# A change to a kernel

A Trainium2 kernel in Tile. Each change is traced through the code before it is run; then its result is given, and at the end why.

## The inputs

From the reference program:

~~~python
D_MODEL = 1024
BATCH = 1
SEQ = 256
DEPTH = 1
CTX_LEN = 256
GRID_W = 64
N_HEADS = 8
HEAD_DIM = 64
D_ATTN = N_HEADS * 2 * HEAD_DIM
D_HYENA = D_MODEL
SHORT_CONV = 3
FILTER_EMB = 33
FILTER_ORDER = 64
DECAY_TARGET = 1e-2
FAST_DECAY_PCT = 0.3
SLOW_DECAY_PCT = 1.5
D_FF = 2816
ROPE_THETA = 10000.0
Q_BLOCK = 128
N_MOD = 9
N_PROJ = 3 * D_HYENA + 3 * D_ATTN + 2 * D_MODEL
SPLITS = (3 * D_HYENA, 3 * D_HYENA + D_ATTN, 3 * D_HYENA + 2 * D_ATTN, 3 * D_HYENA + 3 * D_ATTN)
EPS = 1e-6
RWKV_HEAD = 64
RWKV_HEADS = 8
RWKV_DIM = RWKV_HEADS * RWKV_HEAD
W_LORA = 64
A_LORA = 64
G_LORA = 128
DECAY_SCALE = math.exp(-0.5)
LNX_EPS = 64e-5
ATT_HEADS = 8
ATT_KV_HEADS = 2
ATT_HEAD = 64
ATT_DIM = ATT_HEADS * ATT_HEAD
KV_DIM = ATT_KV_HEADS * ATT_HEAD
WINDOW = 128
BLOCK = 128
NEG_INF = -1e30
N_EXPERTS = 16
CAPACITY_FACTOR = 2
EXPERT_FF = 1024
NORM_EPS = 1e-6
RWKV_COLS = 3 * RWKV_DIM + G_LORA + 2 * W_LORA + 2 * A_LORA
_drawn_inputs = setup_inputs
def setup_inputs(seed=0):
    out = dict(first_inputs(seed))
    for name, value in second_inputs(seed + 1).items():
        if name != "x":
            out[name + "_2"] = value
    return out
def setup_inputs(seed=0):
    import zlib
    import numpy as np
    out = dict(_drawn_inputs(seed))
    spreads = {}
    factors = {'norm_g': 3.218,
     'hy_conv_b': 47.46,
     'filt_b1': 5.152,
     'filt_b2': 4.894,
     'filt_b3': 3.166,
     'filt_freq': 8.0,
     'lambda_q1': 5.025,
     'lambda_k1': 7.134,
     'subln_g': 92.349,
     'w_up_f_2': 3.54,
     'w_up_b_2': 3.886,
     'k_k_2': 200.0,
     'ln_x_b_2': 7.825,
     'attn_sink_2': 14.864,
     'a_up_f_2': 2.703,
     'a_up_b_2': 2.935,
     'k_a_2': 3.783,
     'ln_x_w_2': 2.955}
    for name, (base, spread) in spreads.items():
        noise = np.random.default_rng([zlib.crc32(name.encode()), seed]).standard_normal(out[name].shape)
        drawn = base * np.exp(spread * noise) if base else spread * noise
        out[name] = jnp.asarray(drawn.astype(out[name].dtype))
    for name, factor in factors.items():
        out[name] = (out[name] * factor).astype(out[name].dtype)
    return out
~~~

## The kernel

This version passes the check below. Parts that the changes do not touch are left out, as marked.

~~~python
import itertools
import math
from contextlib import ExitStack
import numpy as np
import concourse.bass as bass
import concourse.tile as tile
from concourse import mybir
F32 = mybir.dt.float32
F32R = mybir.dt.float32r
BF16 = mybir.dt.bfloat16
U32 = mybir.dt.uint32
I32 = mybir.dt.int32
AF = mybir.ActivationFunctionType
ALU = mybir.AluOpType
AX = mybir.AxisListType
PSUM = bass.MemoryType.PSUM
T = 256
D = 1024
KT = 8
# ... lines 20 to 22 left out
TWO_PI_HI = 6.28125
TWO_PI_LO = 2.0 * math.pi - 6.28125
ROUND = 12582912.0
DECAY = math.exp(-0.5)
RAW, RAW2 = 27, 14
DIAG = 2
EARLY = 2
WEAVE = 4, 2, 1
NORM = 3
SQJ = 1
START = 9
# ... lines 34 to 40 stand in the diff
_PV = [
    ("c", 8), ("c_ctx", 8), ("b_ada", 72), ("norm_g", 48), ("hy_conv_w", 72), ("hy_conv_b", 24),
    ("hy_bias", 8), ("subln_g", 1), ("norm_mix_g_2", 8), ("mu_prev_2", 15), ("mu_next_2", 15),
    ("a0_f_2", 4), ("a0_b_2", 4), ("k_k_2", 4), ("k_a_2", 4), ("r_k_2", 4), ("ln_x_w_2", 4), ("ln_x_b_2", 4),
    ("norm_ffn_g_2", 8),
]
_PVO = {}
_n = 0
for _name, _w in _PV:
    _PVO[_name] = _n
# ... lines 51 to 54 left out
        self.tiles = tiles
    def __getitem__(self, i):
        return self.tiles[i[1]][i[0], i[2]]
class Net:
    def __init__(self, tc, A, out):
        self.tc, self.nc, self.A, self.out = tc, tc.nc, A, out
        self.es = ExitStack()
        self.cst = self.pool("cst", 1, side="left")
        self.psum_pool("ps1", mm=3, at=3, aux=2)
# ... lines 64 to 66 left out
        self.ident = self.cst.tile([128, 128], F32, name="ident")
        nc.scalar.dma_start(out=self.ident, in_=A["ident"])
# ... lines 69 to 71 left out
        self.eps = self.cst.tile([128, 1], F32, name="eps")
        nc.vector.memset(self.eps, EPS)
    def pool(self, name, bufs, space=None, side=None, es=None):
# ... lines 75 to 80 left out
    def psum_pool(self, name, **banks):
        if hasattr(self, "psx"):
            self.psx.close()
        self.psx = ExitStack()
        self.banks = banks
        self.ps = self.pool(name, 1, space=PSUM, es=self.psx)
    def pt(self, tag, shape):
        return self.ps.tile(shape, F32, name=tag, tag=tag, bufs=self.banks[tag])
    def p(self, name, i=0, n=1):
        o = _PVO[name] + i
        return self.pv[:, o:o + n]
    def mm(self, shape):
        return self.pt("mm", shape)
    def at(self, shape):
        return self.pt("at", shape)
    def aux(self, shape):
        return self.pt("aux" if "aux" in self.banks else "a0", shape)
# ... lines 98 to 103 left out
    def weights(self, src, ring=False):
        nc = self.nc
        kt, cols = src.shape[1:]
        raw = self.raw_tile() if ring else self.wp.tile([128, kt, cols], F32, name="raw", tag="raw", bufs=self.n_raw)
        nc.sync.dma_start(out=raw, in_=src)
# ... lines 109 to 111 left out
        for k in range(0, kt, n):
            self.split(raw[:, k:k + n], hi[:, k:k + n], lo[:, k:k + n])
        return hi, lo
    def split(self, src, hi, lo, eng=None):
        self.high = self.nc.scalar.copy(out=hi, in_=src)
        self.low = (eng or self.nc.vector).tensor_tensor(out=lo, in0=src, in1=hi.bitcast(F32), op=ALU.subtract)
    def mm3(self, ps, w, x, first, last):
        nc = self.nc
        nc.tensor.matmul(out=ps, lhsT=w[0], rhs=x[0], start=first, stop=False)
        nc.tensor.matmul(out=ps, lhsT=w[0], rhs=x[1], start=False, stop=False)
        nc.tensor.matmul(out=ps, lhsT=w[1], rhs=x[0], start=False, stop=last)
    def gemm(self, *args, **kw):
        for _ in self.gemm_steps(*args, **kw):
            pass
    def gemm_steps(self, src, x, n, consume, c0=0, c1=None, steps=1, ring=False):
        i = 0
        for c in range(c0, src.shape[0] if c1 is None else c1):
            hi, lo = self.weights(src[c], ring)
            kt, w = src.shape[2:]
            for m in range(w // 128):
                ps = self.mm([128, n])
                s = slice(m * 128, m * 128 + 128)
# ... lines 134 to 141 left out
    def run(steps):
        for _ in steps:
            pass
    @staticmethod
    def weave(main, side, per=1):
        for _ in main:
            for _ in range(per):
                next(side, None)
    def square_sum(self, x, out, table=False):
        nc = self.nc
        junk = self.wk.tile([128, 512], BF16, name="sqj", tag="sqj", bufs=SQJ)
        nc.scalar.activation(out=junk[:, 0:x.shape[-1]], in_=x, func=AF.Square, accum_out=out)
        if table:
            nc.scalar.activation(out=self.junk, in_=junk[:, 0:1], func=AF.Sqrt)
    def rstd(self, parts):
        nc = self.nc
        r = self.wk.tile([128, 1], F32, name="rstd", tag="rstd", bufs=6)
        if parts.shape[-1] > 1:
            nc.vector.tensor_reduce(out=r, in_=parts, axis=AX.X, op=ALU.add)
            parts = r
        nc.scalar.activation(out=r, in_=parts, func=AF.Sqrt, scale=1.0 / D, bias=self.eps)
        nc.vector.reciprocal(out=r, in_=r)
        return r
    def stats(self, n=1):
        return [self.wk.tile([128, 4], F32, name="stat", tag="stat", bufs=18) for _ in range(n)]
    def diagonal(self, col, pool=None):
        d = (pool or self.wk).tile([128, 128], F32, name="diag", tag="diag", bufs=4 if pool else DIAG)
        self.dins = self.nc.vector.tensor_scalar(out=d, in0=self.ident, scalar1=col, scalar2=None, op0=ALU.mult).ins
        return d
    def row(self, a, pool, tag, blocks):
        nc = self.nc
        part = self.wk.tile([128, 2, 8], F32R, name="rparts", tag="rparts")
        nc.vector.tensor_copy(out=part[:, 0], in_=a)
        nc.vector.tensor_tensor(out=part[:, 1], in0=a, in1=part[:, 0].bitcast(F32), op=ALU.subtract)
        ps = self.aux([16, 128])
        nc.tensor.transpose(out=ps, in_=part.bitcast(F32).rearrange("p a j -> p (a j)"), identity=self.ident)
        out = []
        for n in range(2):
# ... lines 180 to 184 left out
            out.append(pool.tile([128, 512], F32, name="row", tag=tag, bufs=2))
            nc.scalar.copy(out=out[n], in_=po)
        return out
    def turned(self, ps, s, k, diag):
        for tt, d in enumerate(diag):
            self.nc.tensor.matmul(out=ps[:, tt * 128:tt * 128 + 128], lhsT=s[tt][:, k * 128:k * 128 + 128], rhs=d, start=True, stop=True)
    def ada_start(self):
        nc = self.nc
        self.sc = self.wk.tile([128, 8, 2], F32, name="sc")
        for v, nm in enumerate(("c", "c_ctx")):
            nc.scalar.activation(out=self.sc[:, :, v], in_=self.p(nm, 0, 8), func=AF.Silu)
# ... lines 196 to 201 left out
        nc.vector.tensor_tensor(out=self.blocks, in0=self.ident[0:16, 0:8], in1=self.ident[0:16, 8:16], op=ALU.add)
    def ada_raw(self, chunk, q, half, pool, bufs):
        raw = pool.tile([128, 4, 256], F32, name="araw", tag="araw", bufs=bufs)
        self.nc.sync.dma_start(out=raw, in_=self.A["w_ada"][chunk * 4 + q, :, half * 4:half * 4 + 4, :])
        return raw
    def ada_pe(self, chunk, q, pool):
        nc = self.nc
        ps = self.at([2, 256])
        for half in range(2):
            raw = self.ada_raw(chunk, q, half, pool, 10)
# ... lines 212 to 214 left out
        row = pool.tile([2, 256], F32, name="arow", tag="arow", bufs=2)
# ... lines 216 to 222 left out
    def ada_steps(self, items, pool, bufs=2):
        nc = self.nc
        late = []
        def finish(chunk, q, accs):
            for v, acc in enumerate(accs):
                ps = self.aux([128, 2])
                for m in range(2):
                    nc.tensor.matmul(out=ps[:, m:m + 1], lhsT=acc[:, m * 128:m * 128 + 128], rhs=self.ones[:, 0:1],
                                     start=True, stop=True)
                o = chunk * 8 + q * 2
                nc.vector.tensor_tensor(out=self.mods[:, o:o + 2, v], in0=ps, in1=self.p("b_ada", o, 2), op=ALU.add)
        for chunk, q, nv in items:
            accs = [pool.tile([128, 256], F32, name="acc", tag="acc", bufs=4) for _ in range(nv)]
            for half in range(2):
                raw = self.ada_raw(chunk, q, half, pool, bufs)
# ... lines 238 to 252 left out
        for v, nm in enumerate(("c", "c_ctx")):
            self.nc.sync.dma_start(out=self.scr[v], in_=self.A[nm][0:1].partition_broadcast(128))
            self.nc.scalar.activation(out=self.scr[v], in_=self.scr[v], func=AF.Silu)
    def ada_late(self, pool, rows):
# ... lines 257 to 260 left out
        for chunk in range(2, 9):
            nv = 2 if chunk < 5 else 1
            part = pool.tile([128, 2, 8, 2], F32, name="apart", tag="apart", bufs=2)
            for j in range(8):
                raw = pool.tile([128, D], F32, name="araw", tag="araw", bufs=2)
# ... lines 266 to 286 left out
    def postnorm(self, s, y, sums, squares, which=(0, 1)):
        nc = self.nc
        for tt in which:
# ... lines 290 to 296 left out
    def products(self, s, y, out):
        junk = self.wk.tile([128, 512], BF16, name="syj", tag="syj")
        self.nc.vector.scalar_tensor_tensor(out=junk[:, 0:y.shape[-1]], in0=y, scalar=2.0, in1=s, op0=ALU.mult, op1=ALU.mult,
                                            accum_out=out[:, 1])
# ... lines 301 to 310 left out
        nc.vector.reciprocal(out=new[:, 2:3], in_=new[:, 2:3])
# ... lines 312 to 319 left out
    def prenorm(self, s, v, g, shift, scale, h, squares=None):
# ... lines 321 to 335 left out
    def ffn_hidden(self, l, h, y, n, pl, side=iter(())):
# ... lines 337 to 339 left out
        for part, nt in enumerate(FF_PARTS):
            hid = [pl.tile([128, nt, n], F32R, name=f"hid{i}", tag=f"hid{i}") for i in "hl"]
            for j in range(0, nt, 2):
# ... lines 343 to 345 left out
                for i, w in enumerate((wg, wu)):
                    for m in range(2):
# ... lines 348 to 351 left out
                        if i == 0:
                            a.append(pl.tile([128, n], F32, name="act", tag="act", bufs=2))
# ... lines 354 to 362 left out
            for c in range(2):
                w = self.weights(self.A[f"w_ff_out{l}{part}"][c])
                for tt in range(n // 128):
                    if c == 0 and tt < 2:
                        if tt == 0:
                            first = [self.out_tile(hid, w, i, 0, nt - 1) for i in range(2)]
# ... lines 369 to 378 left out
    def out_tile(self, hid, w, tt, k0=0, k1=None, ps=None):
# ... lines 380 to 386 left out
    def ffn_last(self, w, hid, y, t0, row, sums, out, sy=None):
        nc = self.nc
        for tt in range(2):
# ... lines 390 to 398 left out
    def first_ffn(self):
# ... lines 400 to 412 left out
        part = lambda x, i: [q[:, :, cut[i]] for q in x]
# ... lines 414 to 420 left out
        with ExitStack() as es2:
# ... lines 422 to 437 left out
            for q in range(4):
# ... lines 439 to 456 left out
                for j in range(2):
                    k = 2 * q + j
                    for i in range(2):
                        t = self.wk.tile([128, T], F32, name="nt", tag="nt", bufs=3)
                        nc.scalar.activation(out=t, in_=y[:, k, cut[i]], func=AF.Identity, scale=a[:, j, i:i + 1],
                                             bias=self.mods[:, k, i:i + 1])
# ... lines 463 to 466 left out
        hid = self.ffn_hidden(0, h, yt, 2 * T, pl, side)
        for _ in side:
            pass
        ctx = []
        for tt in range(2):
            ctx.append(pl.tile([128, D], F32, name="ctx", tag="araw", bufs=2))
            nc.sync.dma_start(out=ctx[tt], in_=self.A["xc"][1, :, tt])
        def norms(i, sums):
            s = (self.xs, ctx)[i]
            sq = self.stats(2)
# ... lines 477 to 483 left out
        sums = self.stats(4)
# ... lines 485 to 487 left out
        row = self.post_row(pl, "act", "rblocks", 1, 1, 2, 0.5)
# ... lines 489 to 494 left out
        for _ in side:
            pass
        es.close()
    def filters(self, pl, pf, h3):
        dft = []
        for i in range(2):
            dft.append([pl.tile([128, 2, 128], F32R, name=f"dft{i}{q}") for q in "hl"])
# ... lines 502 to 545 left out
        ps = self.aux([128, 2])
# ... lines 547 to 552 left out
    def hyena_filter(self, pl, h3, n, dft):
        nc = self.nc
        C, S = dft[0], dft[1]
        c0 = n * 256
        part = lambda nm: [pl.tile([128, 2, 256], F32R, name=f"{nm}{i}", tag=f"{nm}{i}") for i in "hl"]
# ... lines 558 to 596 left out
        nc.vector.reciprocal(out=rn[:, j0:j0 + 2], in_=rn[:, j0:j0 + 2])
# ... lines 598 to 612 left out
    def hyena_conv(self, pl, n, dft, u, ypre):
        nc = self.nc
        C, S, CT, ST = dft
        K, rn = self.hy[n]
        part = lambda nm: [pl.tile([128, 2, 512], F32R, name=f"{nm}{i}", tag=f"{nm}{i}") for i in "hl"]
        ut = part("ut")
        for tt in range(2):
# ... lines 620 to 793 left out
    def second_ffn(self):
        self.weight_pool(4, 3)
        with ExitStack() as es:
# ... lines 797 to 801 left out
            hid = self.ffn_hidden(1, h, y, T, pl)
# ... lines 803 to 808 left out
            last = self.ffn_last(w, hid, y, 0, row, sums, out, sy)
# ... lines 810 to 813 left out
    def attend(self, pa, qq, kk, v, g, o):
# ... lines 815 to 817 left out
        for m in range(2):
# ... lines 819 to 846 left out
            sq = self.wk.tile([128, T], F32, name="sq", tag="nt", bufs=3)
# ... lines 848 to 852 left out
        nc.vector.reciprocal(out=r, in_=r)
# ... lines 854 to 863 left out
    def block2(self):
        nc = self.nc
        A = self.A
# ... lines 867 to 871 left out
        gates = ph.tile([128, 16, T], F32, name="gates")
# ... lines 873 to 922 left out
        self.raw = self.pool("moe_raw", 1, side="right", es=self.raw_es)
        self.count = itertools.count()
        pc = self.pool("route_const", 1, side="right", es=self.raw_es)
        for nm, shape in (("iota", [128, T + 4]), ("stack", [64, 256]), ("slotmask", [16, 128])):
# ... lines 927 to 931 left out
        nc.vector.tensor_tensor(out=wr, in0=wr, in1=self.p("norm_ffn_g_2", 0, 8).unsqueeze(2).broadcast_to([128, KT, 16]), op=ALU.mult)
        self.ss = pc.tile([128, 2, 4], F32, name="ss")
        with ExitStack() as es2:
# ... lines 935 to 949 left out
            def logits(c, tt):
# ... lines 951 to 956 left out
                sq = pr.tile([128, T], F32, name="sq2", tag="sq2", bufs=2)
# ... lines 958 to 982 left out
        for nm, shape in (("rc", [128, 6, 128]), ("r64", [128, 9, 64]), ("d8", [128, 8])):
# ... lines 984 to 1000 left out
        A = self.A
# ... lines 1002 to 1024 left out
    def rwkv_keys(self, ur):
        nc = self.nc
        kk = self.kkn
        for p in range(4):
            nc.vector.tensor_scalar(out=kk[:, p, :], in0=ur[:, 4 + p, :], scalar1=self.p("k_k_2", p), scalar2=None, op0=ALU.mult)
            sq = self.wk.tile([128, T], F32, name="sq", tag="nt", bufs=3)
# ... lines 1031 to 1049 left out
    def lanes(self, pl, ur, q, kv, fill):
        nc = self.nc
        slots = []
        for i in range(4):
            L = {"i": i}
            for nm in ("bb", "kh"):
                L[nm] = pl.tile([128, 4, 128], F32, name=f"{nm}{i}")
                nc.gpsimd.memset(L[nm], 0.0)
            for nm in ("ab", "ak", "hb", "hk", "bt", "kt"):
                L[nm] = pl.tile([128, 4, 64], F32, name=f"{nm}{i}")
            for nm, shape in (("W", [128, 2, T]), ("kr", [128, 2, T]), ("Wv", [128, T]), ("t0", [128, T]), ("t1", [128, T]),
                              ("cp", [128, 4, 8]), ("nt", [128, 4, 8]), ("sub", [128, 4, 8]),
                              ("sm", [128, 16])):
                L[nm] = pl.tile(shape, F32, name=f"{nm}s{i}")
# ... lines 1064 to 1100 left out
    def lane(self, L, p, d, ur):
# ... lines 1102 to 1109 left out
        last = 63 if d == 0 else 0
        ps = PS([128, 2, T])
        for tt in range(2):
# ... lines 1113 to 1132 left out
        for dst, src in ((bb, t0), (kh, t1)):
# ... lines 1134 to 1136 left out
        for src, strict, incl in ((bb, ab, hb), (kh, ak, hk)):
# ... lines 1138 to 1146 left out
        first, cs = (0, slice(0, 3)) if d == 0 else (1, slice(1, 4))
        for src, dst in ((bb, bt), (kh, kt)):
# ... lines 1149 to 1155 left out
        ps = PS([128, 2, 4, 64])
# ... lines 1157 to 1167 left out
        order = list(range(4)) if d == 0 else [3, 2, 1, 0]
        for n, c in enumerate(order):
            X = ak[:, c, :]
# ... lines 1171 to 1178 left out
            if n < 3:
                ps = PS([128, 64])
                self.mm_heads(ps, bt[:, c, :], U[:, c, :])
                nx = order[n + 1]
# ... lines 1183 to 1187 left out
        ps = PS([128, 4, 64])
        for n, c in enumerate(order):
# ... lines 1190 to 1198 left out
    def mm_heads(self, ps, w, x, start=True, stop=True):
        for r in HEADS:
            self.nc.tensor.matmul(out=ps[r], lhsT=w[r], rhs=x[r], start=start, stop=stop)
    def inverse(self, L, d):
        nc = self.nc
        PS = lambda: self.pt(f"a{L['i']}", [128, 4, 64])
# ... lines 1205 to 1215 left out
        nc.vector.tensor_reduce(out=cp, in_=P.rearrange("p u (b t) -> p u t b", b=8), axis=AX.X, op=ALU.add)
        X = L["t0"].rearrange("p (u s t) -> p u s t", u=4, s=8)
        nc.vector.tensor_tensor(out=X, in0=cp.unsqueeze(2).broadcast_to([128, 4, 8, 8]),
                                in1=self.d8.unsqueeze(1).unsqueeze(3).broadcast_to([128, 4, 8, 8]), op=ALU.mult)
        ps = self.pt(f"a{L['i']}", [128, 4, 8, 8])
        nc.tensor.matmul(out=ps, lhsT=self.rc[:, 5, :], rhs=X, start=True, stop=True)
# ... lines 1222 to 1224 left out
        for n in range(7):
            s = n if d == 0 else 7 - n
            r = slice(s + 1, 8) if d == 0 else slice(0, s)
# ... lines 1228 to 1235 left out
        ps = self.pt(f"a{L['i']}", [64, 4, 128])
        for j in range(4):
            nc.tensor.transpose(out=ps[:, j, :], in_=NT[:, j, :], identity=self.ident)
# ... lines 1239 to 1248 left out
    def rwkv_out(self, L, p, ur):
        nc = self.nc
        rc = self.rc
        PS = lambda shape: self.pt(f"a{L['i']}", shape)
# ... lines 1253 to 1255 left out
        nc.vector.tensor_reduce(out=mean, in_=y, axis=AX.X, op=ALU.add)
        nc.vector.tensor_scalar(out=mean, in0=mean, scalar1=1.0 / 64, scalar2=None, op0=ALU.mult)
        nc.vector.tensor_tensor(out=y, in0=y, in1=b4(mean), op=ALU.subtract)
        sq = L["t0"].rearrange("p (c t) -> p c t", c=4)
        nc.scalar.activation(out=sq, in_=y, func=AF.Square)
        nc.vector.tensor_reduce(out=var, in_=sq, axis=AX.X, op=ALU.add)
        nc.scalar.activation(out=var, in_=var, func=AF.Sqrt, scale=1.0 / 64, bias=self.eps_ln)
        nc.vector.reciprocal(out=var, in_=var)
        nc.vector.tensor_tensor(out=y, in0=y, in1=b4(var), op=ALU.mult)
        yield
        ps = PS([128, T])
        for c in range(4):
            for hh in range(2):
                r = slice(64 * hh, 64 * hh + 64)
                nc.tensor.matmul(out=ps[r, c * 64:c * 64 + 64], lhsT=y[r, c, :], rhs=self.ident[r, r], start=True, stop=True)
# ... lines 1271 to 1278 left out
        ps = PS([128, T])
# ... lines 1280 to 1282 left out
        ps = PS([128, T])
# ... lines 1284 to 1293 left out
    def banded_values(self, pl, kv, L):
        nc = self.nc
        ps = self.pt(f"a{L['i']}", [128, 2, 128])
        for tt in range(2):
            nc.tensor.transpose(out=ps[:, tt, :], in_=kv[:, 1, tt * 128:tt * 128 + 128], identity=self.ident)
        nc.scalar.copy(out=self.v2, in_=ps)
    def banded(self, L, j, q, kv):
        nc = self.nc
        PS = lambda shape: self.pt(f"a{L['i']}", shape)
        for g in range(2):
            hd = 4 * g + j
            r = slice(64 * g, 64 * g + 64)
# ... lines 1306 to 1311 left out
            nc.vector.tensor_reduce(out=st[:, 0:2], in_=s, axis=AX.X, op=ALU.max)
            nc.vector.tensor_scalar(out=st[:, 0:2], in0=st[:, 0:2], scalar1=sink, scalar2=-1.0, op0=ALU.max, op1=ALU.mult)
            nc.scalar.activation(out=st[:, 2:4], in_=st[:, 0:2], func=AF.Exp, bias=sink)
            for qt in range(2):
                nc.scalar.activation(out=s[:, qt, :], in_=s[:, qt, :], func=AF.Exp, bias=st[:, qt:qt + 1], accum_out=st[:, 4 + qt:5 + qt])
            yield
            nc.vector.tensor_tensor(out=st[:, 2:4], in0=st[:, 2:4], in1=st[:, 4:6], op=ALU.add)
            nc.vector.reciprocal(out=st[:, 2:4], in_=st[:, 2:4])
# ... lines 1320 to 1322 left out
            for qt in range(2):
                for kt in range(2):
                    nc.tensor.transpose(out=ps[:, kt, qt * 128:qt * 128 + 128], in_=s[:, qt, kt * 128:kt * 128 + 128], identity=self.ident)
# ... lines 1326 to 1329 left out
            for kt in range(2):
                nc.tensor.matmul(out=ps[r], lhsT=self.v2[:, kt, r], rhs=pT[:, kt, :], start=(kt == 0), stop=(kt == 1))
            nc.scalar.copy(out=q[r, j, :], in_=ps[r])
            yield
    def moe(self):
        nc = self.nc
        A = self.A
        es = ExitStack()
        pm = self.pool("moe", 1, es=es, side="right")
        x4 = self.x4
# ... lines 1340 to 1345 stand in the diff
            ss = pr.tile([128, 2, 2], F32, name="rr")
            nc.vector.tensor_reduce(out=ss[:, 0, :], in_=self.ss, axis=AX.X, op=ALU.add)
            nc.scalar.activation(out=ss[:, 1, :], in_=ss[:, 0, :], func=AF.Sqrt, scale=1.0 / D, bias=self.eps)
            nc.scalar.activation(out=self.junk, in_=ss[:, 1, 0:1], func=AF.Exp, scale=-1.0)
            nc.vector.reciprocal(out=ss[:, 0, :], in_=ss[:, 1, :])
            ss = ss[:, 0, :]
            st = pr.tile([128, 2, 2], F32, name="rst")
            for tt in range(2):
                nc.vector.tensor_reduce(out=st[:, 0, tt:tt + 1], in_=self.logits[tt], axis=AX.X, op=ALU.max, negate=True)
            nc.vector.tensor_tensor(out=st[:, 0, :], in0=st[:, 0, :], in1=ss, op=ALU.mult)
            aff = pr.tile([128, 2, E], F32, name="aff")
            for tt in range(2):
                nc.scalar.activation(out=aff[:, tt, :], in_=self.logits[tt], func=AF.Exp, scale=ss[:, tt:tt + 1],
# ... lines 1359 to 1365 stand in the diff
            at = pr.tile([16, T], F32, name="at")
            nc.vector.tensor_copy(out=at, in_=ps)
            top = pr.tile([16, 2, CAP], F32, name="top")
            val = top[:, 1, :]
            iu = pr.tile([16, CAP], U32, name="iu")
            sels = [pr.tile([16, E, 8], F32, name=f"sel{i}") for i in range(2)]
            d = pr.tile([128, 2, E, 8], F32, name="dist")
            tc = pr.tile([64, 16], F32, name="tc")
            h = [pm.tile([128, 2, 2, T], F32R, name=f"hm{p}", tag=f"h{p}") for p in range(4)]
            for tt in range(2):
                hf = pr.tile([128, D], F32, name="hf", tag=("P2", "hf")[tt])
                for p in range(4):
                    if p % 2 == 0:
                        s = slice(p * 256, p * 256 + 512)
                        with self.tc.issue_after(last.ins) if tt else ExitStack():
# ... lines 1381 to 1390 stand in the diff
                            self.tc.keep_in_program_order(nc.tensor.matmul(
                                out=rows[p][j][:, rds], lhsT=h[p][:, q, tt, j * 128:j * 128 + 128], rhs=P[:, tt, rds], start=(q + tt == 0),
                                stop=(q + tt == 2)))
            for rd in range(4):
                s = slice(rd * 8, rd * 8 + 8)
                nc.vector.max(out=val[:, s], in_=at)
                nc.vector.max_index(out=iu[:, s], in_max=val[:, s], in_values=at)
                if rd < 3:
                    nc.vector.match_replace(out=at, in_to_replace=val[:, s], in_values=at, imm_value=-1.0)
                nc.vector.tensor_copy(out=top[:, 0, s], in_=iu[:, s])
                sel = sels[rd % 2]
# ... lines 1402 to 1414 stand in the diff
                    nc.scalar.activation(out=P[:, :, rd], in_=d, func=AF.Relu, scale=-1.0, bias=self.ones[:, 0:1])
                else:
# ... lines 1417 to 1471 stand in the diff
            nc.scalar.activation(out=a, in_=g, func=AF.Silu)
            if e == E - 1:
                nc.scalar.activation(out=self.junk, in_=self.ones[:, 0:1], func=AF.Sqrt, bias=a[:, 0:1])
# ... lines 1475 to 1496 stand in the diff
            a = activate(e)
            next(ahead)
            hid = hidden(a)
# ... lines 1500 to 1535 stand in the diff
    def warm(self, pool):
        self.idle = pool.tile([128, 512], BF16, name="idle")
        self.nc.gpsimd.memset(self.idle, 1.0)
    def busy(self, n):
        ps = self.aux([128, 512])
        for _ in range(n):
            self.tc.keep_in_program_order(self.nc.tensor.matmul(out=ps, lhsT=self.idle[:, 0:128], rhs=self.idle, start=True, stop=True))
    def raw_tile(self):
        n = next(self.count) - RAW - 12
        pool, bufs = (self.raw, RAW) if n < 0 or n % (RAW + RAW2) >= RAW2 else (self.raw2, RAW2)
        return pool.tile([128, 4, 256], F32, name="raw", tag="raw", bufs=bufs)
def cols(v, n):
    return np.ascontiguousarray(v.reshape(n, 128).T)
def pack(w, cols):
    r, c = w.shape
    return w.reshape(r // 128, 128, c // cols, cols).transpose(2, 1, 0, 3)
def layout(inputs):
    I = {k: np.asarray(v) for k, v in inputs.items()}
    A = {}
    A["pv"] = np.concatenate([cols(I[nm], w) for nm, w in _PV], axis=1)
    A["ident"] = np.eye(128, dtype=np.float32)
    xc = np.concatenate([I["x"][0], I["ctx"][0]], axis=0)
    A["xc"] = xc.reshape(2, 2, 128, D).transpose(0, 2, 1, 3)
    for l in range(2):
        A[f"w_ff_in{l}"] = pack(I["w_ff_in"][0, l], 256)
        for part, nt in enumerate(FF_PARTS):
            a = 128 * sum(FF_PARTS[:part])
            A[f"w_ff_out{l}{part}"] = pack(I["w_ff_out"][0, l, a:a + 128 * nt], 512)
    A["w_ada"] = pack(I["w_ada"][0, :, 0:2 * D], 256)
    A["w_adat"] = I["w_ada"][0, :, 2 * D:].T.reshape(56, 128, D)
    A["c"], A["c_ctx"] = (I[nm].reshape(1, D) for nm in ("c", "c_ctx"))
    for nm in ("w_in", "w_hy_out", "w_da_out", "w_o"):
        A[nm] = pack(I[nm][0], 256)
    w1 = np.zeros((64, 64), np.float32)
    w1[:33] = I["filt_w1"][0]
    vec = [I[nm][0][:, None] for nm in ("filt_b1", "filt_b2", "filt_b3", "filt_freq", "lambda_q1", "lambda_k1",
                                       "lambda_q2", "lambda_k2")]
    pad = np.zeros((64, 8), np.float32)
    f = np.concatenate([w1, I["filt_w2"][0], I["filt_w3"][0], I["filt_w3"][0]] + vec + [pad], axis=1)
    A["fpk"] = np.concatenate([f, f], axis=0)
    A["filt_w4"] = np.concatenate([I["filt_w4"][0]] * 2, axis=0)
    t = np.linspace(0.0, 1.0, T).astype(np.float32)[:, None]
    om = np.float32(2.0 * math.pi) * np.arange(T, dtype=np.float32)[:, None] / np.float32(T)
    fr = np.linspace(1e-4, 15, 16).astype(np.float32)[None, :]
    z = np.concatenate([t, np.cos(fr * om), -np.sin(fr * om)], axis=1).T.astype(np.float32)
    A["zT"] = np.concatenate([z[:, 0::2], z[:, 1::2]], axis=1)
    A["delta"] = np.abs(np.linspace(math.log(1e-2) / 1.5, math.log(1e-2) / 0.3, D)).astype(np.float32)[None, :]
    A["tcol"] = -t[:, 0].reshape(128, 2)
    th = 2.0 * math.pi * (np.arange(T) + 0.5)[None, :] * np.arange(T)[:, None] / (2 * T)
    order = np.concatenate([np.arange(128), np.arange(255, 127, -1)])
    C, S = np.cos(th)[:, order], np.sin(th)[:, order]
    m = np.stack([C, S, C.T, S.T]).reshape(4, 2, 128, T).transpose(2, 0, 1, 3).astype(np.float32)
    half = np.stack([C, S])[:, :, 0:128].reshape(2, 128, 2, 128).transpose(1, 0, 2, 3).astype(np.float32)
    for nm, x in (("dft", m), ("dft_half", half)):
        high = (np.round(x * 1024) / 1024).astype(np.float32)
        A[nm] = np.stack([high, x - high])
    inv = 10000.0 ** (-np.arange(0, 32, 2) / 32.0)
    pos = np.stack([np.arange(T) // 64, np.arange(T) % 64])
    ang = np.stack([pos[a][None, :] * inv[:, None] for a in (0, 0, 1, 1)]).reshape(64, T)
    sgn = np.repeat(np.array([-1.0, 1.0, -1.0, 1.0]), 16)[:, None]
    cs = np.stack([np.cos(ang), np.sin(ang) * sgn])
    cs = np.concatenate([cs, cs], axis=1)
    A["rope"] = np.concatenate([cs * 0.125, cs]).transpose(1, 0, 2).astype(np.float32)
# ... lines 1599 to 1605 stand in the diff
    q = w[:, 1920:2432].reshape(D, 2, 4, 64).transpose(0, 2, 1, 3).reshape(D, 512)
    A["w2_fill"] = pack(np.concatenate([q, w[:, 2432:]], axis=1), 128)
    A["w_proj_rwkv_2"] = pack(I["w_proj_rwkv_2"][0], 256)
    A["w_proj_attn_2"] = pack(I["w_proj_attn_2"][0].reshape(2, 4, 64, D).transpose(1, 0, 2, 3).reshape(512, D), 256)
    A["w_out_2"] = pack(I["w_out_2"][0], 256).reshape(4, 128, 2, 4, 256).transpose(0, 2, 1, 3, 4).reshape(8, 128, 4, 256)
    A["w2c"] = np.stack([np.concatenate([I["w_up_f_2"][0], I["w_up_b_2"][0]]), np.concatenate([I["a_up_f_2"][0], I["a_up_b_2"][0]])],
                        axis=1)
    A["g_up_2"] = I["g_up_2"][0]
    A["w0"] = np.stack([I["w0_f_2"][0], I["w0_b_2"][0]])[None]
    i = np.arange(128)
# ... lines 1616 to 1619 left out
    one = lambda x: x.astype(np.float32)
    A["rc"] = np.stack([
        f32(blk(64)) * (one(s <= t) - one(s6 < 32)), f32(blk(64)) * (one(s < t) - one(s6 < 32)),
        f32(blk(64)) * (one(s >= t) - one(s6 >= 32)), f32(blk(64)) * (one(s > t) - one(s6 >= 32)),
        f32(blk(64)), f32(blk(8))], axis=1).astype(np.float32)
    t = t[:, :64]
    blk = lambda n: (s6 // n == t // n)
    A["r64"] = np.stack([
        f32(s6 < t), f32(s6 <= t), f32(s6 > t), f32(s6 >= t), f32(s6 == t), f32(blk(8)),
        *(one(s6 == t) - one(blk(2 * n) & ~blk(n)) for n in (8, 16, 32))], axis=1).astype(np.float32)
# ... lines 1630 to 1633 left out
    A["sink"] = I["attn_sink_2"]
    A["gfin"] = I["norm_final_g_2"][None]
    A["slotmask"] = np.repeat(np.eye(16), 8, axis=1).astype(np.float32)
    A["iota"] = np.concatenate([np.tile(np.arange(T), (128, 1)), i[:, None] + np.array([[0, 128]]), -i[:, None] - np.array([[0, 128]])], axis=1).astype(np.float32)
# ... lines 1638 to 1648 left out
def kernel(**inputs):
    import concourse.bacc as bacc
    from concourse.bass_utils import run_bass_kernel_spmd
    nc = bacc.Bacc("TRN2", target_bir_lowering=False, num_devices=1)
    arrays = {k: np.ascontiguousarray(v) for k, v in layout(inputs).items()}
    aps = {k: nc.dram_tensor(k, v.shape, mybir.dt.from_np(v.dtype), kind="ExternalInput").ap() for k, v in arrays.items()}
    out = nc.dram_tensor("out_0_dram", (1, T, D), F32, kind="ExternalOutput").ap()
# ... lines 1656 to 1659 left out
~~~

## The check

Each version is built for the chip and then run in the instruction-level simulator with its race detector on. The run must end, and the outputs must be finite and agree with the reference within bounds. A version can fail by a data race, a semaphore race, a deadlock, NaN or inf, wrong values, a read of memory that it has not written, or a refusal by the build. The simulator fills memory that was never written with NaN and refuses most reads of bytes that still belong to an earlier tile. Tile gives a tile its slot at its first write; tiles of one tag take their slots in the order in which the code first writes them, while other ready work may be reordered; a deadlock over slots is found when the kernel is built.

## Change 1, to the kernel above

~~~diff
--- before.py
+++ after.py
@@ -34,7 +34,7 @@
 SIDE = 1, 1, 3
 ADA, ADAN = ((1, 3), (0, 3)), (1, 2, 2, 0)
 CUT = 512
-WARM = 4, 4, 0, 8, 4
+WARM = 4, 8, 4
 FILL, FILL_RATE = 4, 0.31
 HEADS = (slice(0, 64), slice(64, 128))
 QUARTERS = tuple(slice(32 * i, 32 * i + 32) for i in range(4))
@@ -1340,6 +1340,24 @@
         E, CAP = 16, 32
         col = pm.tile([128, 2, E], F32, name="col")
         self.raw2 = self.pool("moe_raw2", 1, es=es, side="left")
+        def load(src):
+            raw = self.raw_tile()
+            nc.sync.dma_start(out=raw, in_=src)
+            return raw
+        def product(src, x, ps, first=0):
+            for k in range(KT):
+                raw = load(src[first + k])
+                for j, q in enumerate(QUARTERS):
+                    nc.tensor.matmul(out=ps[q], lhsT=x(k), rhs=raw[:, j, :], start=(k == 0), stop=(k == KT - 1))
+                if k % 2:
+                    yield
+        gates = {}
+        def gate_up(e):
+            gates[e] = [self.mm([128, 256])]
+            x = lambda k: xg[k // 2][:, k % 2, e, :]
+            yield from product(A["exp_w_gate_2"], x, gates[e][0], e * KT)
+            gates[e].append(self.pt("a0", [128, 256]))
+            yield from product(A["exp_w_up_2"], x, gates[e][1], e * KT)
         with ExitStack() as es2:
             pr = self.pool("route", 1, es=es2, side="right")
             self.warm(pr)
@@ -1359,7 +1377,7 @@
                                      bias=st[:, 0, tt:tt + 1], accum_out=st[:, 1, tt:tt + 1])
             nc.vector.reciprocal(out=st[:, 1, :], in_=st[:, 1, :])
             last = nc.vector.tensor_tensor(out=aff, in0=aff, in1=st[:, 1, :].unsqueeze(2).broadcast_to([128, 2, E]), op=ALU.mult)
-            self.busy(WARM[4])
+            self.busy(WARM[2])
             ps = self.mm([16, T])
             for tt in range(2):
                 self.tc.keep_in_program_order(nc.tensor.transpose(out=ps[:, tt * 128:tt * 128 + 128], in_=aff[:, tt, :], identity=self.ident))
@@ -1381,10 +1399,8 @@
                             nc.vector.tensor_scalar(out=hf[:, s], in0=x4[:, tt, s], scalar1=ss[:, tt:tt + 1], scalar2=None, op0=ALU.mult)
                     self.split(hf[:, p * 256:p * 256 + 256], h[p][:, 0, tt], h[p][:, 1, tt], nc.gpsimd)
             P = pr.tile([128, 2, 4, E, 8], F32R, name="P2", tag="P2")
-            rows = {}
+            rows = [[self.pt(tag, [128, 4, E, 8]) for _ in range(2)] for tag in ("mm", "a0", "a1")]
             def gather(p, rds):
-                if p not in rows:
-                    rows[p] = [self.pt(tag, [128, 4, E, 8]) for tag in (("mm", "mm"), ("a0", "a0"), ("a1", "a1"), ("a2", "a3"))[p]]
                 for j in range(2):
                     for q in range(2):
                         for tt in range(2):
@@ -1402,13 +1418,14 @@
                 nc.vector.tensor_tensor(out=sel, in0=top[:, 0, s].unsqueeze(1).broadcast_to([16, E, 8]),
                                         in1=self.slotmask.rearrange("p (e s) -> p e s", e=E), op=ALU.mult)
                 if rd == 0:
-                    self.busy(WARM[3])
+                    self.busy(WARM[1])
                 ps = self.pt(("a2", "a3")[rd % 2], [128, E, 8])
                 self.tc.keep_in_program_order(nc.tensor.matmul(out=ps, lhsT=self.ones[0:16, :], rhs=sel, start=True, stop=True))
-                if rd < 3:
-                    self.busy(WARM[rd])
-                if rd == 2:
-                    gather(0, slice(0, 2))
+                if rd == 0:
+                    self.busy(WARM[0])
+                else:
+                    for p in range(3):
+                        gather(p, slice(rd - 1, rd))
                 if rd < 3:
                     for tt in range(2):
                         nc.scalar.activation(out=d[:, tt], in_=ps, func=AF.Abs, bias=self.iota[:, T + 2 + tt:T + 3 + tt])
@@ -1417,55 +1434,38 @@
                     for tt in range(2):
                         nc.vector.tensor_scalar(out=P[:, tt, rd], in0=ps, scalar1=self.iota[:, T + tt:T + tt + 1], scalar2=None,
                                                 op0=ALU.is_equal)
-            for p in (1, 2):
-                gather(p, slice(0, 2))
             xg = []
-            for p in range(4):
-                gather(p, slice(2 if p < 3 else 0, 4))
-                ps = rows[p]
+            def gathered(p):
                 xg.append(pm.tile([128, 2, E, CAP], F32, name=f"xg{p}", tag=f"h{p}"))
                 x = xg[p].rearrange("p j e (r s) -> p j r e s", r=4)
-                nc.scalar.activation(out=x[:, 0], in_=ps[0], func=AF.Copy, scale=self.p("norm_ffn_g_2", 2 * p))
-                nc.vector.tensor_scalar(out=x[:, 1], in0=ps[1], scalar1=self.p("norm_ffn_g_2", 2 * p + 1), scalar2=None, op0=ALU.mult)
-            ps = self.pt("a2", [64, 16])
+                nc.scalar.activation(out=x[:, 0], in_=rows[p][0], func=AF.Copy, scale=self.p("norm_ffn_g_2", 2 * p))
+                nc.vector.tensor_scalar(out=x[:, 1], in0=rows[p][1], scalar1=self.p("norm_ffn_g_2", 2 * p + 1), scalar2=None, op0=ALU.mult)
+            for p in range(3):
+                gather(p, slice(3, 4))
+                gathered(p)
+            rows.append([self.pt(tag, [128, 4, E, 8]) for tag in ("a2", "a3")])
+            ahead = gate_up(0)
+            next(ahead)
+            gather(3, slice(0, 4))
+            gathered(3)
+            next(ahead)
+            next(ahead)
+            ps = self.pt("a0", [64, 16])
             nc.tensor.transpose(out=ps, in_=top.rearrange("p a s -> p (a s)"), identity=self.ident[0:16, 0:16])
             nc.vector.tensor_copy(out=tc, in_=ps)
-            ps = self.pt("a3", [128, 2, 16])
+            ps = self.pt("a0", [128, 2, 16])
             for i in range(2):
                 nc.tensor.matmul(out=ps[:, i, :], lhsT=self.stack[:, 128 * i:128 * i + 128], rhs=tc, start=True, stop=True)
             nc.vector.tensor_copy(out=col, in_=ps)
-        self.psum_pool("psm", eps=3, pt=1, acc0=1, acc1=1, acc2=1, acc3=1)
         pe = self.pool("experts", 1, es=es, side="left")
-        acc = [self.pt(f"acc{j}", [128, 2, 256]) for j in range(4)]
-        for j in range(4):
-            for tt in range(2):
-                nc.tensor.matmul(out=acc[j][:, tt], lhsT=self.ident, rhs=x4[:, tt, j * 256:j * 256 + 256], start=(tt == 0), stop=False)
         gfin = pe.tile([128, D], F32, name="gfin")
-        sq = pe.tile([128, 256], F32, name="sq")
+        sq, sq2 = [pe.tile([128, 256], BF16, name=nm) for nm in ("sq", "sq2")]
         nc.gpsimd.dma_start(out=gfin, in_=A["gfin"][0:1].partition_broadcast(128))
-        def load(src):
-            raw = self.raw_tile()
-            nc.sync.dma_start(out=raw, in_=src)
-            return raw
-        def product(src, x, ps, first=0):
-            for k in range(KT):
-                raw = load(src[first + k])
-                for j, q in enumerate(QUARTERS):
-                    nc.tensor.matmul(out=ps[q], lhsT=x(k), rhs=raw[:, j, :], start=(k == 0), stop=(k == KT - 1))
-                if k % 2:
-                    yield
         def slots(e):
             sc = pe.tile([128, T], F32, name="scat", tag="scat", bufs=2)
             nc.vector.tensor_scalar(out=sc, in0=self.iota[:, 0:T], scalar1=col[:, 0, e:e + 1], scalar2=col[:, 1, e:e + 1],
                                     op0=ALU.is_equal, op1=ALU.mult)
             return sc
-        gates = {}
-        def gate_up(e):
-            gates[e] = [self.pt("eps", [128, 256])]
-            x = lambda k: xg[k // 2][:, k % 2, e, :]
-            yield from product(A["exp_w_gate_2"], x, gates[e][0], e * KT)
-            gates[e].append(self.pt("eps", [128, 256]))
-            yield from product(A["exp_w_up_2"], x, gates[e][1], e * KT)
         def activate(e):
             g, u = gates.pop(e)
             a = pe.tile([128, 256], F32, name="ea", tag="ea", bufs=2)
@@ -1475,22 +1475,25 @@
             nc.vector.tensor_tensor(out=a, in0=a, in1=u, op=ALU.mult)
             return a
         def hidden(a):
-            ps = self.pt("pt", [128, 2, 128])
+            ps = self.pt("a0", [128, 2, 128])
             for h in range(2):
                 nc.tensor.transpose(out=ps[:, h], in_=a[:, h * 128:h * 128 + 128], identity=self.ident)
             hid = pe.tile([128, 2, 128], F32, name="ehid", tag="ehid", bufs=2)
             nc.vector.tensor_copy(out=hid, in_=ps)
             return lambda k: hid[:, k % 2, k // 2 * 32:k // 2 * 32 + 32]
+        banks = [self.pt(tag, [128, 2, 256]) for tag in ("a1", "a1", "a2", "a3")]
+        acc = lambda tt, j: banks[tt + j % 2 * 2][:, j // 2]
+        order = [(j // 2, j) for j in range(4)] + [(1 - j // 2, j) for j in range(4)]
         def scatter(e, ys):
             sc = slots(e)
-            for tt in range(2):
-                for j, q in enumerate(QUARTERS):
-                    nc.tensor.matmul(out=acc[j][:, tt], lhsT=sc[q, tt * 128:tt * 128 + 128], rhs=ys[q], start=False, stop=False)
+            for tt, j in order:
+                q = QUARTERS[j]
+                nc.tensor.matmul(out=acc(tt, j), lhsT=sc[q, tt * 128:tt * 128 + 128], rhs=ys[q], start=False, stop=False)
         def copy_out(ps):
-            ys = pe.tile([128, 256], F32, name="ys", tag="ys", bufs=2)
+            ys = pe.tile([128, 256], F32, name="ys", tag="ys", bufs=2)[:, 0:ps.shape[-1]]
             nc.scalar.copy(out=ys, in_=ps)
             return ys
-        self.run(gate_up(0))
+        self.run(ahead)
         late = None
         for e in range(E - 1):
             ahead = gate_up(e + 1)
@@ -1500,36 +1503,67 @@
             next(ahead)
             if late:
                 scatter(*late)
-            ps = self.pt("eps", [128, 256])
+            else:
+                for i, (tt, j) in enumerate(order):
+                    nc.tensor.matmul(out=acc(tt, j), lhsT=self.ident, rhs=x4[:, tt, j * 256:j * 256 + 256], start=(i < 4), stop=False)
+            ps = self.mm([128, 256])
             self.run(product(A["exp_w_down_2"], hid, ps, e * KT))
             late = e, copy_out(ps)
             self.run(ahead)
         hid = hidden(activate(E - 1))
         scatter(*late)
         sc = slots(E - 1)
-        for j in range(4):
-            ps = self.pt("eps", [128, 256])
-            for half in range(2):
-                raw = load(A["exp_down_last"][2 * j + half])
-                for i, q in enumerate(QUARTERS):
-                    nc.tensor.matmul(out=ps[q], lhsT=hid(4 * half + i), rhs=raw[:, i, :], start=(half == 0), stop=(half == 1))
-            ys = copy_out(ps)
-            s = slice(j * 256, j * 256 + 256)
+        ss = pe.tile([128, 2, 5], F32, name="ss2")
+        def columns(n):
+            if n < 3:
+                ps = self.mm([128, 256])
+                for half in range(2):
+                    raw = load(A["exp_down_last"][2 * n + half])
+                    for i, q in enumerate(QUARTERS):
+                        nc.tensor.matmul(out=ps[q], lhsT=hid(4 * half + i), rhs=raw[:, i, :], start=(half == 0), stop=(half == 1))
+            else:
+                ps = self.mm([128, 128])
+                raw = load(A["exp_down_last"][3 + n]).rearrange("p a b -> p (a b)").rearrange("p (k c) -> p k c", k=KT)
+                for k in range(KT):
+                    nc.tensor.matmul(out=ps[QUARTERS[k % 4]], lhsT=hid(k), rhs=raw[:, k, :], start=(k < 4), stop=(k >= 4))
+            return copy_out(ps)
+        def finish(n, ys):
+            j = min(n, 3)
+            c = slice(0, 256) if n < 3 else slice(128 * (n - 3), 128 * (n - 3) + 128)
+            s = slice(j * 256 + c.start, j * 256 + c.stop)
+            part = [acc(tt, j)[:, c] for tt in range(2)]
             for tt in range(2):
-                nc.tensor.matmul(out=acc[j][:, tt], lhsT=sc[:, tt * 128:tt * 128 + 128], rhs=ys, start=False, stop=(tt == 1))
-            for tt in range(2):
-                nc.scalar.activation(out=sq, in_=acc[j][:, tt], func=AF.Square, accum_out=self.ss[:, tt, j:j + 1])
-                nc.vector.tensor_tensor(out=x4[:, tt, s], in0=acc[j][:, tt], in1=gfin[:, s], op=ALU.mult)
-        r = pe.tile([128, 2], F32, name="fr")
-        nc.vector.tensor_reduce(out=r, in_=self.ss, axis=AX.X, op=ALU.add)
-        nc.scalar.activation(out=r, in_=r, func=AF.Sqrt, scale=1.0 / D, bias=self.eps)
-        nc.vector.reciprocal(out=r, in_=r)
+                nc.tensor.matmul(out=part[tt], lhsT=sc[:, tt * 128:tt * 128 + 128], rhs=ys, start=False, stop=(n in (2, 4)))
+            x = [x4[:, tt, s] for tt in range(2)]
+            nc.scalar.activation(out=sq[:, 0:c.stop - c.start], in_=part[0], func=AF.Square, accum_out=ss[:, 0, n:n + 1])
+            nc.vector.tensor_copy(out=x[1], in_=part[1])
+            nc.vector.scalar_tensor_tensor(out=sq2[:, 0:c.stop - c.start], in0=x[1], scalar=1.0, in1=x[1], op0=ALU.mult, op1=ALU.mult,
+                                           accum_out=ss[:, 1, n:n + 1])
+            if n == 4:
+                r = pe.tile([128, 2], F32, name="fr")
+                nc.vector.tensor_reduce(out=r, in_=ss, axis=AX.X, op=ALU.add)
+                nc.scalar.activation(out=r, in_=r, func=AF.Sqrt, scale=1.0 / D, bias=self.eps)
+            nc.vector.tensor_tensor(out=x[0], in0=part[0], in1=gfin[:, s], op=ALU.mult)
+            nc.vector.tensor_tensor(out=x[1], in0=x[1], in1=gfin[:, s], op=ALU.mult)
+            if n == 4:
+                nc.vector.reciprocal(out=r, in_=r)
+                return r
+        ys = columns(0)
+        for n in range(1, 5):
+            ahead = columns(n)
+            finish(n - 1, ys)
+            ys = ahead
+        r = finish(4, ys)
         for s in (slice(0, 512), slice(512, 1024)):
             x = x4[:, 0, s]
             nc.vector.tensor_scalar(out=x, in0=x, scalar1=r[:, 0:1], scalar2=None, op0=ALU.mult)
             nc.sync.dma_start(out=self.out[0, 0:128, s], in_=x)
             x = x4[:, 1, s]
-            nc.scalar.activation(out=x, in_=x, func=AF.Copy, scale=r[:, 1:2])
+            if s.start == 0:
+                nc.scalar.activation(out=x, in_=x, func=AF.Copy, scale=r[:, 1:2])
+            else:
+                nc.scalar.activation(out=x[:, 0:256], in_=x[:, 0:256], func=AF.Copy, scale=r[:, 1:2])
+                nc.vector.tensor_scalar(out=x[:, 256:512], in0=x[:, 256:512], scalar1=r[:, 1:2], scalar2=None, op0=ALU.mult)
             nc.scalar.dma_start(out=self.out[0, 128:256, s], in_=x)
         es.close()
         self.raw_es.close()
@@ -1599,7 +1633,10 @@
     A["w_router_2"] = I["w_router_2"][0]
     for nm in ("exp_w_gate_2", "exp_w_up_2", "exp_w_down_2"):
         A[nm] = I[nm][0].reshape(16 * KT, 128, 4, 256)
-    A["exp_down_last"] = A["exp_w_down_2"][15 * KT:].reshape(2, 4, 128, 4, 256).transpose(3, 0, 2, 1, 4).reshape(8, 128, 4, 256)
+    last = I["exp_w_down_2"][0, 15].reshape(KT, 128, D)
+    A["exp_down_last"] = np.concatenate([
+        last[:, :, 0:768].reshape(2, 4, 128, 3, 256).transpose(3, 0, 2, 1, 4).reshape(6, 128, 4, 256),
+        last[:, :, 768:].reshape(KT, 128, 2, 128).transpose(2, 1, 0, 3).reshape(2, 128, 4, 256)])
     w = I["w_in_2"][0]
     A["w2_lora"] = pack(w[:, 1536:1920], 128)
     A["w2_rkv"] = pack(w[:, 0:1536], 128)
~~~

### Trace

1. Hunks in order.
   - `WARM` shrinks to three entries.
   - `load`, `product`, `gates` and `gate_up` move up into the routing part. Gate tiles move to tag `mm` and up tiles to `a0`.
   - The transpose warm-up uses `WARM[2]`.
   - `rows` becomes a list of six tiles on `mm`, `a0`, `a1`.
   - `gather` runs per round inside the `rd` loop. A fourth pair goes on `a2`, `a3`, with three steps of `gate_up(0)` around it.
   - The two small routing results move to `a0`. Pool `psm` is gone.
   - `sq` becomes two BF16 tiles.
   - `acc` becomes a function over four `banks` on `a1`, `a1`, `a2`, `a3`. `scatter` follows `order`.
   - The last expert is done in five column groups, with `ss2`, `columns` and `finish`.
   - `exp_down_last` is repacked.

2. Bank counts. The passing code held `("mm", "mm"), ("a0", "a0"), ("a1", "a1"), ("a2", "a3")` live together, each `[128, 4, E, 8]` F32, which is 2048 bytes or one bank. So the pool has at least mm=2, a0=2, a1=2, a2=1, a3=1. That is all eight banks, hence exactly those counts. `WARM[0]`, `[1]`, `[2]` = 4, 8, 4 are the only printed indices, and all are in range.

3. Does a per-round `gather` read P too early? At rd=1 it reads `P[:, tt, 0:1]`, written in round 0. At rd=2 it reads round 1, and at rd=3 round 2. Column 3 comes from `gather(p, slice(3, 4))` after the loop. For each (p, j, rd) the four matmuls have `start` only at q=tt=0 and `stop` at q=tt=1, before the next round begins in that bank. A later start clears bits over the whole bank, but the earlier columns are already complete and their data stays, as the Trainium skill's PSUM page states. `keep_in_program_order` holds the sequence. Closed.

4. Do the `rows` tiles, created before the `busy` tiles, block `a0`? A slot is taken at the first write. `busy(8)` and `busy(4)` write in round 0, and `rows[1]` writes in round 1. On `mm`, the `[16,T]` tile is released by the copy to `at` before `rows[0]`. The sel tiles alternate on `a2` and `a3`, and `rows[3]` follows the last readers of both. No cycle.

5. Early `gate_up(0)`. The first `next` issues k=0,1 reading `xg[0]`. After `gathered(3)`, two more issue k=2..5 on `xg[1]` and `xg[2]`. `self.run(ahead)` issues k=6,7 on `xg[3]`, then the up product. Each index exists when the lambda runs. The gate tile needs an `mm` slot, freed by the two readers in `gathered(0)`. `xg[p]` reuses tag `h{p}` (4096 bytes both) after the last `gather(p)`. The loads come from `self.raw` and `self.raw2`, both opened earlier. Closed.

6. Slots in the expert loop. Tag `mm` is first written as gate0, gate1, down0, gate2, down1, and so on. down0 takes gate0's slot after `activate(0)`. gate2 takes down0's after `copy_out`. down1 takes gate1's after `activate(1)`. Tag `a0`: the `[64,16]` tile, `[128,2,16]`, up0, hid0, up1, hid1. Each up tile is read by `activate` before its hid tile, and each hid tile is freed by the copy to `ehid`. At the end, `columns(n)` is freed by its own `copy_out`. `ys` with two buffers holds n-1 and n, and n-1 is consumed by `finish(n-1)` before `columns(n+1)`. No deadlock.

7. Start flags of the accumulators. `order` is (0,0),(0,1),(1,2),(1,3),(1,0),(1,1),(0,2),(0,3). With `banks[tt + j % 2 * 2][:, j // 2]`, the first four hit bank 0 half 0, bank 2 half 0, bank 1 half 1, bank 3 half 1. That is each bank once, with `start=(i < 4)`. The other four hit bank 1 half 0, bank 3 half 0, bank 0 half 1, bank 2 half 1, without start. Their bits were cleared, so they overwrite. The identity is 128 rows deep and has no row tiling. The seed precedes the first `scatter` at e=1. Closed.

8. Row tiles in `scatter`. `lhsT=sc[q, ...]` has 32 rows in row group j. Formerly bank j was written only by row group j. Now bank 0 gets groups 0 and 2 from positions 0 and 6, bank 2 gets groups 1 and 3 from positions 1 and 7, bank 1 gets groups 2 and 0 from positions 2 and 4, and bank 3 gets groups 3 and 1 from positions 3 and 5. The Trainium skill's PSUM page warns that writes from different row tiles into one bank can collide, and queue order alone is not enough across row tiles. Position 4 reuses row group 0, so it follows position 0, but nothing makes it wait for position 2 in bank 1. On silicon this is a possible collision. The same skill says matmuls start and complete in program order, so the sums do not change in a serial execution. Whether the race detector models overlap of row tiles is not settled by the printed lines. This stays open as the main risk.

9. Layout of the last expert. `last[:, :, 0:768].reshape(2, 4, 128, 3, 256).transpose(3, 0, 2, 1, 4)` gives (j, half, p, i, c), so index 2n+half fits n=0..2. The tail gives (2, p, k, c), flattened to 4×256. `columns` reads it as `(k c)` with k=8 at index 3+n = 6, 7. Quadrant k%4 starts at k<4 and stops at k+4. Both forms place hid(4·half+i) in quadrant i. Values agree.

10. `finish`. c is 0:256 for n<3, 0:128 for n=3, and 128:256 for n=4; s is 768:896 and 896:1024 for the last two. `ss2` columns 0..4 are written for tt=0 by ScalarE and for tt=1 by VectorE, all before the reduce over five. The two-input VectorE operations take at most one PSUM tensor: `x[1]` is in SBUF for the square, and `part[0]` pairs with `gfin`. The BF16 junk output beside an F32 `accum_out` is legal for both engines, since the full-precision sum goes elsewhere. `x4` was last read as a seed at e=0.

11. Reading before stop. `finish(0)` reads banks 0 and 1 while their stop comes at n=2; `finish(1)` and `finish(3)` do the same in banks 2 and 3. The skill says `last_mm` has no observable effect and a synchronised read inside a group is allowed. Tile orders the write before the reads. The n=2 matmul into the other half has start False and adds to set bits. Data is right.

12. Space and tail. `sq` plus `sq2` take the 1024 bytes the old F32 `sq` took, and `ss2` adds 40 bytes, padded to 64. The final `x[:, 0:256]` and `x[:, 256:512]` are disjoint, and the DMA follows both.

13. Weighing. Slots, start flags, layouts and coverage close. The riskiest access is `matmul(out=acc(tt, j), lhsT=sc[q, ...])`, where two row groups share a bank. The order puts four different banks in a row, and in-order completion of matmuls keeps the sums right. No certain fault follows from the printed lines, so the forecast is a pass, with a PSUM bank conflict as the alternative.

Verdict before the run: it passes the check (chance of passing: 68 in 100).

### Result

The version failed with a data race.

~~~text
PsumBankConflict: PSUM bank conflict (core 0): PE WRITE(a1_14943) and the earlier PE WRITE(a1_14943) both use PSUM bank 2, partitions 0-31, and nothing orders them: the earlier instruction is PE instruction #8824 and engine PE is only synchronized with PE instructions through #8803. PSUM collision: two Tensor Engine matmuls from different row tiles (stationary operands at SBUF partitions 64 and 0, tiling mode 32x128) write the same PSUM bank quadrant (partitions 0-127 and 0-127) without ordering. The PE array runs different row tiles of one tiling mode concurrently; on trn2 this is NRT error 1004 (PSUM_COLLISION) at 4 or more fp32 columns per matmul and silently wrong sums at 1-2 columns.
Prior Instruction I-15209 :  PE Matmult out=[dt.float32@a1_14943_set+256:[[512, 128], [1, 256]]] in=[dt.float32@ys_15097_set+16384:[[256, 32], [1, 256]], dt.float32@scat_15205_set+16512:[[256, 32], [1, 128]]] start_tensor_calc=False stop_tensor_calc=False tile_size=(32, 128) tile_position=(64, 0) 
Current Instruction I-15211 :  PE Matmult out=[dt.float32@a1_14943_set:[[512, 128], [1, 256]]] in=[dt.float32@ys_15097_set:[[256, 32], [1, 256]], dt.float32@scat_15205_set+128:[[256, 32], [1, 128]]] start_tensor_calc=False stop_tensor_calc=False tile_size=(32, 128) tile_position=(0, 0) 
~~~

## Trying a fix

Step 8 found this. I-15209 is position 2, `acc(1, 2)` at `+256` from partition 64. I-15211 is position 4, `acc(1, 0)` from partition 0. Both fall in `banks[1]`. Each bank needs one row group, so `banks[j]`, with `stop` regrouped accordingly.

~~~diff
--- before.py
+++ after.py
@@ -1483,5 +1483,5 @@
             return lambda k: hid[:, k % 2, k // 2 * 32:k // 2 * 32 + 32]
         banks = [self.pt(tag, [128, 2, 256]) for tag in ("a1", "a1", "a2", "a3")]
-        acc = lambda tt, j: banks[tt + j % 2 * 2][:, j // 2]
+        acc = lambda tt, j: banks[j][:, tt]
         order = [(j // 2, j) for j in range(4)] + [(1 - j // 2, j) for j in range(4)]
         def scatter(e, ys):
@@ -1534,5 +1534,5 @@
             part = [acc(tt, j)[:, c] for tt in range(2)]
             for tt in range(2):
-                nc.tensor.matmul(out=part[tt], lhsT=sc[:, tt * 128:tt * 128 + 128], rhs=ys, start=False, stop=(n in (2, 4)))
+                nc.tensor.matmul(out=part[tt], lhsT=sc[:, tt * 128:tt * 128 + 128], rhs=ys, start=False, stop=(tt == 1 and n != 3))
             x = [x4[:, tt, s] for tt in range(2)]
             nc.scalar.activation(out=sq[:, 0:c.stop - c.start], in_=part[0], func=AF.Square, accum_out=ss[:, 0, n:n + 1])
~~~

Row group j now writes only bank j, so all four colliding pairs vanish. The first four entries of `order` still hit each bank once, so the seed's `start=(i < 4)` holds. Tile orders the ScalarE and VectorE reads that now share a bank. Tile counts and sizes do not change. The remaining risk is a later fault in code the run had not reached, such as the last expert's column groups or the reads at n=3 before a stop. Chance of passing: 87 in 100.

The patched version stopped with an error in the simulator.

~~~text
RuntimeError: Attempt to read from psum tensor a3_14945 but that data is in the middle of an accumulation group. 
~~~

### A second try, on top of the first

The first fault is gone: the row-tile message no longer appears, and this one, which it hid, concerns `a3_14945`. `banks` is built as `a1`, `a1`, `a2`, `a3`, and `a1_14943` was `banks[1]`, so `a3_14945` is `banks[3]`, where j=3. Groups n=3 and n=4 both accumulate there, and `stop` comes only at n=4, but `finish(3)` reads columns 0:128 of each half before that. The change split those columns, and step 11 took such a read to be allowed. Banks 0 to 2 stop in their own `finish`, on the second half only, and both halves are read without complaint. A repair can read bank 3 after its stop. Stopping at n=3 would leave n=4 accumulating into a closed group, so n=3 keeps its matmuls and n=4 reads all 256 columns.

~~~diff
--- before.py
+++ after.py
@@ -1514,5 +1514,5 @@
         scatter(*late)
         sc = slots(E - 1)
-        ss = pe.tile([128, 2, 5], F32, name="ss2")
+        ss = pe.tile([128, 2, 4], F32, name="ss2")
         def columns(n):
             if n < 3:
@@ -1531,13 +1531,15 @@
             j = min(n, 3)
             c = slice(0, 256) if n < 3 else slice(128 * (n - 3), 128 * (n - 3) + 128)
-            s = slice(j * 256 + c.start, j * 256 + c.stop)
-            part = [acc(tt, j)[:, c] for tt in range(2)]
+            s = slice(j * 256, j * 256 + 256)
+            part = [acc(tt, j) for tt in range(2)]
             for tt in range(2):
-                nc.tensor.matmul(out=part[tt], lhsT=sc[:, tt * 128:tt * 128 + 128], rhs=ys, start=False, stop=(tt == 1 and n != 3))
+                nc.tensor.matmul(out=part[tt][:, c], lhsT=sc[:, tt * 128:tt * 128 + 128], rhs=ys, start=False, stop=(tt == 1 and n != 3))
+            if n == 3:
+                return
             x = [x4[:, tt, s] for tt in range(2)]
-            nc.scalar.activation(out=sq[:, 0:c.stop - c.start], in_=part[0], func=AF.Square, accum_out=ss[:, 0, n:n + 1])
+            nc.scalar.activation(out=sq, in_=part[0], func=AF.Square, accum_out=ss[:, 0, j:j + 1])
             nc.vector.tensor_copy(out=x[1], in_=part[1])
-            nc.vector.scalar_tensor_tensor(out=sq2[:, 0:c.stop - c.start], in0=x[1], scalar=1.0, in1=x[1], op0=ALU.mult, op1=ALU.mult,
-                                           accum_out=ss[:, 1, n:n + 1])
+            nc.vector.scalar_tensor_tensor(out=sq2, in0=x[1], scalar=1.0, in1=x[1], op0=ALU.mult, op1=ALU.mult,
+                                           accum_out=ss[:, 1, j:j + 1])
             if n == 4:
                 r = pe.tile([128, 2], F32, name="fr")
~~~

Every accumulator bank is now read only after its last matmul, the one with `stop`. `ss2` has four columns, each written once for both halves, so the reduce meets no unwritten byte. The last reads cover 768:1024, and both `ys` tiles of bank 3 are consumed before them. Space shrinks by 32 bytes, padding included. The remaining risks are that the stop on columns 384:512 does not close the whole bank, or a fault in the final scaling. Chance of passing: 88 in 100.

The patched version passed the check.

The run confirms that one row group per bank during `scatter`, with bank 3 read after its stop, passes; the patched version was not run on a chip. The first try cures the row-tile conflict. It also gives up the change's placing of the two `tt` halves in different banks: as before the change, both halves of one `j` share a bank, so the ScalarE and VectorE accesses to them are ordered one after the other. The second try only answers the simulator's refusal, since the chip allows a synchronised read before the stop. It gives up the separate reads, squares and scaling of group n=3, which now wait for n=4. It does not show that a stop at n=3 would have been refused. "Closed group" there is a guess about the simulator, since the skill gives `last_mm` no effect.

## Why change 1 failed

The Trainium skill's PSUM page forbids two row tiles of one tiling mode to write one bank × quadrant unordered. Before the change, `acc[j][:, tt]` gave each bank one row group. A chip would be harmed (not run): error 1004 is measured from 4 columns, and these matmuls write 256.

The second rule is the simulator's: it refuses a read of PSUM inside an open accumulation group. The same page allows a synchronised one on the chip.

The trace in hindsight. Step 8 found the fault. It listed "bank 1 gets groups 2 and 0 from positions 2 and 4", found no wait, called it a possible collision on silicon and left it open as the main risk. Its sentence about the sums holds only for the serial execution that it names. In-order issue does not keep the writes apart: the skill's tensor page shows row tiles overlapping, with starts about 4 ns apart. Its doubt whether the detector models row tiles was fair, as the printed check does not say. Step 13 went wrong: it drops that condition with "in-order completion of matmuls keeps the sums right", and forecasts a pass from it. The bank arithmetic of steps 7 and 8 recounts correctly.

Step 11 saw that banks are read before their stop and closed the point from the chip's rule alone. That rule holds on silicon, but the simulator refused such a read of bank 3 once the first conflict was gone.

To carry over. When accumulators of row-tiled matmuls are regrouped over PSUM banks, list the row groups that write each bank; two different ones in one bank × quadrant without a wait can collide even on disjoint columns, and program order on the Tensor engine does not close it. Then list, per bank, the stop and the first read: the simulator can refuse a read in an open group that the chip allows.
